# A change to a kernel

A Trainium2 kernel in raw Bass. Each change is traced through the code before it is run; then its result is given, and at the end why.

## The inputs

From the reference program:

~~~python
D_MODEL = 1024
BATCH = 1
SEQ = 2048
DEPTH = 1
HEAD_DIM = 64
MIX_WIDTH = D_MODEL
RWKV_WIDTH = MIX_WIDTH // 2
ATTN_WIDTH = MIX_WIDTH - RWKV_WIDTH
RWKV_HEADS = RWKV_WIDTH // HEAD_DIM
ATTN_Q_HEADS = ATTN_WIDTH // HEAD_DIM
ATTN_KV_HEADS = 2
ATTN_GROUP = ATTN_Q_HEADS // ATTN_KV_HEADS
DECAY_LORA = 64
ICLR_LORA = 64
GATE_LORA = 128
N_DIRS = 2
WINDOW = 128
BLOCK = 128
REL_BUCKETS = 32
REL_MAX_DIST = 128
D_FF = ((8 * D_MODEL // 3 + 127) // 128) * 128
CONV_WIDTH = 3
NORM_EPS = 1e-6
LNX_EPS = 64e-5
RWKV_SPLITS = [RWKV_WIDTH, 2 * RWKV_WIDTH, 3 * RWKV_WIDTH,
               3 * RWKV_WIDTH + DECAY_LORA, 3 * RWKV_WIDTH + DECAY_LORA + ICLR_LORA]
RWKV_COLS = 3 * RWKV_WIDTH + DECAY_LORA + ICLR_LORA + GATE_LORA
KV_COLS = ATTN_KV_HEADS * HEAD_DIM
ATTN_COLS = ATTN_WIDTH + 2 * KV_COLS
N_IN = RWKV_COLS + ATTN_COLS
kernel_name = "hybrid_rwkv7_swa_convglu_encoder"
_drawn_inputs = setup_inputs
def setup_inputs(seed: int = 0) -> dict:
    key = jax.random.key(seed)
    ks = jax.random.split(key, 26)
    L, C = DEPTH, RWKV_WIDTH
    nrm = lambda k, shape, s: jax.random.normal(k, shape, jnp.float32) * s
    return {
        "x": nrm(ks[0], (BATCH, SEQ, D_MODEL), 1.0),
        "g_mix": 1.0 + nrm(ks[1], (L, D_MODEL), 0.02),
        "w_in": nrm(ks[2], (L, D_MODEL, N_IN), D_MODEL ** -0.5),
        "mu_prev": jax.random.uniform(ks[3], (L, RWKV_COLS), jnp.float32, 0.0, 0.5),
        "mu_next": jax.random.uniform(ks[4], (L, RWKV_COLS), jnp.float32, 0.0, 0.5),
        "w0": jax.random.uniform(ks[5], (L, N_DIRS, C), jnp.float32, -6.5, -1.0),
        "w2": nrm(ks[6], (L, N_DIRS, DECAY_LORA, C), 0.1),
        "a0": nrm(ks[7], (L, N_DIRS, C), 0.3),
        "a2": nrm(ks[8], (L, N_DIRS, ICLR_LORA, C), 0.5 * ICLR_LORA ** -0.5),
        "g2": nrm(ks[9], (L, GATE_LORA, C), GATE_LORA ** -0.5),
        "k_k": 0.85 + nrm(ks[10], (L, C), 0.05),
        "k_a": 1.0 + nrm(ks[11], (L, C), 0.05),
        "r_k": nrm(ks[12], (L, RWKV_HEADS, HEAD_DIM), 0.1),
        "lnx_w": 1.0 + nrm(ks[13], (L, C), 0.02),
        "lnx_b": nrm(ks[14], (L, C), 0.01),
        "q_gain": 1.0 + nrm(ks[15], (L, HEAD_DIM), 0.02),
        "k_gain": 1.0 + nrm(ks[16], (L, HEAD_DIM), 0.02),
        "rel_bias": nrm(ks[17], (REL_BUCKETS, ATTN_Q_HEADS), 0.3),
        "sink": nrm(ks[18], (L, ATTN_Q_HEADS), 0.5),
        "w_out": nrm(ks[19], (L, MIX_WIDTH, D_MODEL), MIX_WIDTH ** -0.5),
        "g_ffn": 1.0 + nrm(ks[20], (L, D_MODEL), 0.02),
        "w_up": nrm(ks[21], (L, D_MODEL, 2 * D_FF), D_MODEL ** -0.5),
        "conv_w": nrm(ks[22], (L, CONV_WIDTH, 2 * D_FF), CONV_WIDTH ** -0.5),
        "conv_b": nrm(ks[23], (L, 2 * D_FF), 0.01),
        "w_down": nrm(ks[24], (L, D_FF, D_MODEL), D_FF ** -0.5),
    }
def setup_inputs(seed=0):
    import zlib
    import numpy as np
    out = dict(_drawn_inputs(seed))
    spreads = {}
    factors = {'g_mix': 3.504,
     'w2': 4.276,
     'lnx_w': 28.062,
     'lnx_b': 60.821,
     'q_gain': 8.0,
     'k_gain': 8.0,
     'rel_bias': 7.87,
     'sink': 8.0,
     'g_ffn': 12.647,
     'conv_b': 24.917}
    for name, (base, spread) in spreads.items():
        noise = np.random.default_rng([zlib.crc32(name.encode()), seed]).standard_normal(out[name].shape)
        drawn = base * np.exp(spread * noise) if base else spread * noise
        out[name] = __import__('jax').numpy.asarray(drawn.astype(out[name].dtype))
    for name, factor in factors.items():
        out[name] = (out[name] * factor).astype(out[name].dtype)
    return out
~~~

## The kernel

This version passes the check below. Parts that the changes do not touch are left out, as marked.

~~~python
from contextlib import ExitStack
import numpy as np
import concourse.bass as bass
from concourse import mybir
ALU = mybir.AluOpType
ACT = mybir.ActivationFunctionType
AX_X = mybir.AxisListType.X
F32 = mybir.dt.float32
F32R = mybir.dt.float32r
P = 128
T = 2048
DM = 1024
KD = DM // P
NT = 512
TN = T // NT
HD = 64
RW = 512
RU = RW // P
# ... lines 19 to 61 left out
def prime(eng, sems):
    for s in sems:
        eng.sem_inc(s, 1)
# ... lines 65 to 127 left out
def start_block(nc, K):
    with ExitStack() as ctx:
# ... lines 130 to 144 left out
        def loaded(eng, n):
            if n == 0:
                eng.wait_ge(S["const_in"], 32)
            eng.wait_ge(S[f"x_in{n}"], 16 * KD if n == 0 else 16)
# ... lines 149 to 188 left out
def attn_project_block(nc, K):
    with ExitStack() as ctx:
# ... lines 191 to 206 left out
        with nc.Block() as block:
# ... lines 208 to 214 left out
            def _(pe):
                def sums(g):
# ... lines 217 to 228 left out
                for m in range(QK + 1):
                    for n in range(TN):
# ... lines 231 to 243 left out
                        if 1 <= g <= VG:
                            sums(g - 1)
# ... lines 246 to 248 left out
            STEPS = TN - 1 + KD
            product_done = lambda g: g // TN * STEPS + (g % TN + 1 if g % TN < TN - 1 else STEPS)
            @block.scalar
            def _(act):
# ... lines 253 to 256 left out
                def split(m):
                    act.wait_ge(S["w_in"], 16 * m + 16)
                    for k in range(KD):
                        if m >= 1:
                            act.wait_ge(S["projected"], (m - 1) * STEPS + TN - 1 + k + 1)
# ... lines 262 to 305 left out
def end_phase(nc, sems):
    nc.clear_and_free_semaphores(list(sems.values()))
    nc.all_engine_barrier()
def attention_block(nc, K):
    HH = AH // 2
    with ExitStack() as ctx:
# ... lines 312 to 334 left out
        def wait(eng, name, value):
            if not isinstance(value, int) or value > 0:
                eng.wait_ge(S[name], value)
        def item(b, h):
            return (b, h) if h >= 0 else (b - 1, h + AH)
        def blocks(eng, body):
            body(0)
            body(1)
            with eng.Fori(2, NB - 1) as b:
                body(b)
            body(NB - 1)
        with nc.Block() as block:
# ... lines 347 to 360 left out
            def _(pe):
# ... lines 362 to 396 left out
                def slot(b, h, scores=True):
                    if scores:
                        score(b, h)
                    for lag, stage in ((2, turn), (3, weigh)):
                        if has(item(b, h - lag)[0]) and (scores or h - lag < 0):
                            stage(*item(b, h - lag))
# ... lines 403 to 408 left out
            def _(act):
                act.wait_ge(S["q_zeroed"], 1)
                def stage(b, j):
                    rows = slice(HD * j, HD * j + HD)
                    wait(act, "scored", b * AH - AH + HH * j + HH)
                    nc.scalar.activation(q_heads[rows, HH * j:HH * j + HH, :],
                                         K.qk[rows, 0:HH, bass.ds(b * P, P)], ACT.Copy,
                                         scale=HD ** -0.5).then_inc(S[f"q_staged{j}"], 1)
# ... lines 417 to 431 left out
                def body(b):
                    lo, hi = window(b)
                    for h in range(AH):
# ... lines 435 to 442 left out
                        if h == 1:
                            if has(b - 1):
                                sink_exp(b - 1, 1)
                                stage(b, 1)
                        if h == 5:
                            sink_exp(b, 0)
                            if not (isinstance(b, int) and b == NB - 1):
                                stage(b + 1, 0)
                        if h == 6 and has(b - 1):
                            copy_out(b - 1)
                stage(0, 0)
                stage(0, 1)
# ... lines 455 to 512 left out
def rwkv_project_block(nc, K):
    RKV = 3 * RU
    with ExitStack() as ctx:
# ... lines 516 to 530 left out
        with nc.Block() as block:
# ... lines 532 to 549 left out
            def pairs(eng, tile):
                for b in range(2):
                    tile(0, b, True, False)
                with eng.Fori(1, R_TILES // 2 - 1) as i:
# ... lines 554 to 634 left out
def gates_block(nc, K):
    CN = NT // L
    with ExitStack() as ctx:
# ... lines 638 to 652 left out
        done = lambda eng, name, n: eng.wait_ge(S[name], n + 2)
        free = lambda eng, name, n: eng.wait_ge(S[name], n + 1)
        def over(eng, body):
            with eng.Fori(0, TN // 2) as i:
# ... lines 657 to 750 left out
def recurrence_block(nc, K):
# ... lines 752 to 755 left out
    with ExitStack() as ctx:
# ... lines 757 to 819 left out
        def done(eng, name, d, c, j=0, per=1):
            eng.wait_ge(S[name][d], c * per + j + 2)
        def free(eng, name, d, c, j=0, per=1):
            eng.wait_ge(S[name][d], c * per + j + 1)
        def start_transpose(eng, tt, d, c):
            done(eng, "asb", d, c)
            eng.wait_ge(S["dm"][d], c * ND + 1)
            tt(DT[d][:, :, :], a_low[d][:, :, :], over_units(mask_of("pair_low2")), ALU.mult).then_inc(
                S["dt0"][d], 1)
            done(eng, "dt0", d, c)
            tt(DT[d][:, :, :], DT[d][:, :, :], over_units(K.const("ident")), ALU.add).then_inc(
                S["dt1"][d], 1)
        def chunks(eng, prep0, main):
            prep0(0)
            with eng.Fori(0, LAST) as c:
# ... lines 835 to 1111 left out
                        done(dve, "ab", d, c)
                        free(dve, "u", d, c)
                        tt(halves2(D[d]), twice(B1[:, :, 0:L]), blocks2(mask_of("pair_up2")),
                           ALU.mult).then_inc(S["d0"][d], 1)
                        done(dve, "d0", d, c)
                        tt(D[d][:, :, :], D[d][:, :, :], ident, ALU.add).then_inc(S["d1"][d], 1)
                        free(dve, "y", d, c)
                        tt(halves2(rb_bd[d]), twice(B1[:, :, L:]), blocks2(mask_of("incl2")),
                           ALU.mult).then_inc(S["rb"][d], 1)
                        done(dve, "ak", d, c)
                        tt(halves2(rk_bd[d]), twice(B2[:, :, L:]), blocks2(mask_of("incl2")),
                           ALU.mult).then_inc(S["rk"][d], 1)
                        free(dve, "x", d, c)
                        tt(halves2(ak_bd[d]), twice(B2[:, :, 0:L]), blocks2(mask_of("strict2")),
                           ALU.mult).then_inc(S["akb"][d], 1)
                        if d == 1:
                            start_transpose(dve, tt, d, c)
                    for d in range(2):
                        done(dve, "bt", d, c)
                        free(dve, "h", d, c)
                        nc.vector.tensor_copy(btok_bd[d][:, :, :], bank[d][1][:, :, :]).then_inc(
                            S["bb"][d], 1)
                    for l in range(ND):
                        for d in range(2):
                            done(dve, "dm", d, c, l, ND)
                            tt(D[d][:, :, :], bank[d][1][:, :, :], D[d][:, :, :], ALU.add).then_inc(
                                S["dup"][d], 1)
                        if l < NT_:
                            for d in range(2):
                                done(dve, "dtm", d, c, l, NT_)
                                tt(DT[d][:, :, :], bank[d][2][:, :, :], DT[d][:, :, :], ALU.add).then_inc(
                                    S["dtup"][d], 1)
                        if nxt:
                            for d in range(2):
                                if l == 0:
                                    prep_scan(c + 1, d)
                                if l == ND - 1:
                                    prep_scaled(c + 1, d)
                    for d in range(2):
                        done(dve, "u", d, c)
                        free(dve, "y", d, c)
                        tt(us[d][:, :, :], bank[d][0][:, :, :], xs[d][:, :, :], ALU.add).then_inc(S["uc"][d], 1)
                    for d in range(2):
                        done(dve, "y", d, c)
                        to = K.y[:, :, tokens(c, d)]
                        done(dve, "h", d, c)
                        tt(H[d][:, :, :], bank[d][1][:, :, :], H[d][:, :, :], ALU.add).then_inc(
                            S["h1"][d], 1)
                        for rows, cols in HALVES:
                            op = tt(to[rows], turn(bank[d][2][rows, :, cols], d), to[rows], ALU.add)
                        op.then_inc(S["y_add"][d], 1)
                        done(dve, "h1", d, c)
                        done(dve, "dec_live", d, c)
                        tt(H[d][:, :, :], H[d][:, :, :],
                           dec_live[d][:, :].unsqueeze(2).to_broadcast([P, RU, P]), ALU.mult).then_inc(
                            S["h2"][d], 1)
                def prep0(c):
                    for f in (prep_scan, prep_scaled):
                        for d in range(2):
                            f(c, d)
                chunks(dve, prep0, main)
        end_phase(nc, {(n, d): s[d] for n, s in S.items() for d in range(2)} | {"i": init})
def finish_rwkv_block(nc, K):
    STEPS = TN * RU
    with ExitStack() as ctx:
        sb = lambda n, s: ctx.enter_context(nc.sbuf_tensor("finish_" + n, s, F32))
        ps = lambda n, s: ctx.enter_context(nc.psum_tensor("finish_" + n, s, F32))
        S = semaphores(nc, ctx, "finish", [
            "mean", "square_mean", "dot", "gate", "centred", "norm0", "key3", "bonus", "with_bonus", "done",
            "squared", "log", "inv", "norm1", "key1", "key0", "key2", "attn_in", "w_in", "rkv_in0",
            "rkv_in1", "rest"])
        rkv = sb("rkv", [P, 2, NT // L, 3 * RU, L])
        icl = sb("icl", [P, 2, 2, NT // L, RU, L])
        g2 = sb("g2", [P, RW])
        yc, sq, inv, z, key, bonus = (sb(n, [P, 2, NT]) for n in ("yc", "sq", "inv", "z", "key", "bonus"))
        rest = sb("rest", [P, RU])
        p_mean, p_var, p_dot, p_gate = (ps(n, [P, 2, NT]) for n in ("p_mean", "p_var", "p_dot", "p_gate"))
        by_chunk = lambda ap: ap.rearrange("p (c t) -> p c t", t=L)
        def done(eng, name, g):
            if g >= 0:
# ... lines 1192 to 1197 stand in the diff
                        n, u = step // RU, step % RU
                        stage(step, step % 2, n, n % 2, u)
        toks = lambda n: slice(n * NT, (n + 1) * NT)
        loaded = lambda eng, n: eng.wait_ge(S[f"rkv_in{n % 2}"], 48 * (n // 2 + 1))
        with nc.Block() as block:
            @block.sync
            def _(sp):
                for n in range(TN):
                    at = slice(n * (NT // L), (n + 1) * (NT // L))
                    for name in ("bonus", "key3", "key2", "key0"):
                        done(sp, name, (n - 1) * RU - 1)
                    sp.dma_start(rkv[:, n % 2].rearrange("p c m t -> p c (m t)"),
                                 K.rkv.rearrange("c p m t -> p c (m t)")[:, at, :]).then_inc(
                        S[f"rkv_in{n % 2}"], 16)
                    for d in range(2):
                        g = GATES.index(f"iclr{d}") * RU * L
                        sp.dma_start(icl[:, n % 2, d].rearrange("p c m t -> p c (m t)"),
                                     K.gates.rearrange("c p m t -> p c (m t)")[:, at, g:g + RU * L]).then_inc(
                            S[f"rkv_in{n % 2}"], 16)
                    if n == 0:
                        sp.dma_start(g2[:, :], K.d["g2"]).then_inc(S["w_in"], 16)
                sp.dma_start(K.attn[:, :, :], K.attn_out).then_inc(S["attn_in"], 16)
                sp.wait_ge(S["attn_in"], 16)
            @block.tensor
            def _(pe):
                ones = K.const("heads_ones")
                def mean(g, b, n, nb, u):
                    done(pe, "centred", g - 2)
                    pe.matmul(p_mean[:, b], ones, K.y[:, u, toks(n)], start=True, stop=True).then_inc(
                        S["mean"], 1)
                def sums(g, b, n, nb, u):
                    done(pe, "squared", g)
                    done(pe, "log", g - 2)
                    pe.matmul(p_var[:, b], ones, sq[:, b], start=True, stop=True).then_inc(
                        S["square_mean"], 1)
                    done(pe, "key3", g)
                    done(pe, "bonus", g - 2)
                    pe.matmul(p_dot[:, b], ones, key[:, b], start=True, stop=True).then_inc(S["dot"], 1)
                    if g == 0:
                        pe.wait_ge(S["w_in"], 16)
# ... lines 1238 to 1244 stand in the diff
                act.wait_ge(S["rest"], 1)
                def key_and_square(g, b, n, nb, u):
                    done(act, "key0", g)
                    nc.scalar.activation(key[:, b], key[:, b], ACT.Identity, scale=K.vec("k_a", u),
                                         bias=rest[:, u:u + 1]).then_inc(S["key1"], 1)
                    done(act, "centred", g)
                    done(act, "square_mean", g - 2)
                    nc.scalar.activation(sq[:, b], yc[:, b], ACT.Square).then_inc(S["squared"], 1)
                def inverse_root(g, b, n, nb, u):
                    done(act, "square_mean", g)
                    done(act, "norm0", g - 2)
                    nc.scalar.activation(inv[:, b], p_var[:, b], ACT.Ln, scale=1.0 / HD,
                                         bias=K.vec("ln_eps")).then_inc(S["log"], 1)
                    done(act, "log", g)
                    nc.scalar.activation(inv[:, b], inv[:, b], ACT.Exp, scale=-0.5).then_inc(S["inv"], 1)
                def affine(g, b, n, nb, u):
                    done(act, "norm0", g)
                    nc.scalar.activation(z[:, b], z[:, b], ACT.Identity, scale=K.vec("lnx_w", u),
                                         bias=K.vec("lnx_b", u)).then_inc(S["norm1"], 1)
                steps(act, key_and_square, inverse_root, affine)
            @block.gpsimd
            def _(pool):
                tt = nc.gpsimd.tensor_tensor
                def iclr_sum(g, b, n, nb, u):
                    loaded(pool, n)
                    done(pool, "dot", g - 2)
                    tt(by_chunk(key[:, b]), icl[:, nb, 0, :, u, :], icl[:, nb, 1, :, u, :],
                       ALU.add).then_inc(S["key0"], 1)
                def times_k(g, b, n, nb, u):
# ... lines 1274 to 1293 stand in the diff
                    done(dve, "inv", g)
# ... lines 1295 to 1311 stand in the diff
    with ExitStack() as ctx:
        sb = lambda n, s, t=F32: ctx.enter_context(nc.sbuf_tensor("out_" + n, s, t))
        S = semaphores(nc, ctx, "out", ["w_in0", "w_in1", "x_in", "w_hi", "w_lo", "mix_hi", "mix_lo",
                                        "summed", "added", "saved"])
        w = sb("w", [P, 2, 2, KD, P])
        w_hi = sb("w_hi", [P, 2, 2, P], F32R)
        w_lo = sb("w_lo", [P, 2, 2, P], F32R)
        mix_hi = sb("mix_hi", [P, 2, T], F32R)
        mix_lo = sb("mix_lo", [P, 2, T], F32R)
        xt = sb("xt", [P, 2, T])
        p_o = ctx.enter_context(nc.psum_tensor("out_p", [P, 2, TN, NT], F32))
        mix = lambda k: K.y[:, k] if k < RU else K.attn[:, k - RU]
        steps = [(mp, k) for mp in range(MP) for k in range(KD)]
        with nc.Block() as block:
            @block.sync
            def _(sp):
                def save(mp):
                    for i in range(2):
                        sp.wait_ge(S["added"], (2 * mp + i + 1) * TN)
                        sp.dma_start(K.x2_dram[2 * mp + i], K.x2[:, 2 * mp + i]).then_inc(S["saved"], 16)
                for mp in range(MP):
                    if mp >= 2:
                        sp.wait_ge(S["w_lo"], (mp - 1) * KD)
                    for i in range(2):
                        sp.dma_start(w[:, mp % 2, i], K.d["w_out"][2 * mp + i]).then_inc(
                            S[f"w_in{mp % 2}"], 16)
                    if mp >= 1:
                        save(mp - 1)
                    sp.dma_start(xt[:, :, :], K.d["xT"][:, 2 * mp:2 * mp + 2, :]).then_inc(S["x_in"], 16)
                save(MP - 1)
                sp.wait_ge(S["saved"], 16 * KD)
            @block.tensor
            def _(pe):
                for g, (mp, k) in enumerate(steps):
                    b = g % 2
                    pe.wait_ge(S["w_lo"], g + 1)
                    pe.wait_ge(S["mix_lo"], g + 1)
                    for i in range(2):
                        for n in range(TN):
                            if k == 0 and mp >= 1:
                                pe.wait_ge(S["added"], ((mp - 1) * 2 + i) * TN + n + 1)
                            toks = slice(n * NT, (n + 1) * NT)
                            product(pe, p_o[:, i, n], w_hi[:, b, i], w_lo[:, b, i], mix_hi[:, b, toks],
                                    mix_lo[:, b, toks], k == 0, k == KD - 1).then_inc(S["summed"], 1)
            SUMS = 2 * TN
            @block.scalar
            def _(act):
                for g, (mp, k) in enumerate(steps):
                    b = g % 2
                    if g >= 2:
                        act.wait_ge(S["summed"], (g - 1) * SUMS)
                    act.wait_ge(S[f"w_in{mp % 2}"], 32 * (mp // 2 + 1))
                    nc.scalar.copy(w_hi[:, b], w[:, mp % 2, :, k]).then_inc(S["w_hi"], 1)
                    nc.scalar.copy(mix_hi[:, b], mix(k)).then_inc(S["mix_hi"], 1)
            @block.vector
            def _(dve):
                def split(g):
                    mp, k = steps[g]
                    b = g % 2
                    dve.wait_ge(S["w_hi"], g + 1)
                    nc.vector.tensor_tensor(w_lo[:, b], w[:, mp % 2, :, k], w_hi[:, b].bitcast(F32),
                                            ALU.subtract).then_inc(S["w_lo"], 1)
                    dve.wait_ge(S["mix_hi"], g + 1)
                    nc.vector.tensor_tensor(mix_lo[:, b], mix(k), mix_hi[:, b].bitcast(F32),
                                            ALU.subtract).then_inc(S["mix_lo"], 1)
                split(0)
                for g, (mp, k) in enumerate(steps):
                    if g + 1 < len(steps):
                        split(g + 1)
                    if k == KD - 1:
                        dve.wait_ge(S["x_in"], 16 * (mp + 1))
                        for i in range(2):
                            for n in range(TN):
                                dve.wait_ge(S["summed"], g * SUMS + i * TN + n + 1)
                                toks = slice(n * NT, (n + 1) * NT)
                                nc.vector.tensor_tensor(K.x2[:, 2 * mp + i, toks], p_o[:, i, n], xt[:, i, toks],
                                                        ALU.add).then_inc(S["added"], 1)
        end_phase(nc, S)
def second_norm_block(nc, K):
    with ExitStack() as ctx:
# ... lines 1392 to 1396 left out
        programs = norm_programs(K, S, lambda k, n: K.x2[:, k, n * NT:(n + 1) * NT], lambda eng, n: None,
# ... lines 1398 to 1409 left out
def up_block(nc, K):
    with ExitStack() as ctx:
# ... lines 1412 to 1426 left out
        def pairs(eng, body):
            with eng.Fori(0, FT - 1) as j:
                body(j, False)
            body(FT - 1, True)
        with nc.Block() as block:
# ... lines 1432 to 1451 left out
            def _(pe):
                prime(pe, [S[n] for n in by_pe])
                def body(j, last):
                    for half, c in enumerate("gv"):
# ... lines 1456 to 1465 left out
            def _(act):
# ... lines 1467 to 1474 left out
                def body(j, last):
                    for half, c in enumerate("gv"):
# ... lines 1477 to 1492 left out
            def _(dve):
# ... lines 1494 to 1502 left out
                def body(j, last):
                    for half, c in enumerate("gv"):
# ... lines 1505 to 1525 left out
def down_block(nc, K):
    SLOTS = FT // 2
    with ExitStack() as ctx:
# ... lines 1529 to 1543 left out
        def quarters(eng, body):
            with eng.Fori(0, TN - 1) as n:
# ... lines 1546 to 1738 left out
~~~

## The check

Each version is built for the chip and then run in the instruction-level simulator with its race detector on. The run must end, and the outputs must be finite and agree with the reference within bounds. A version can fail by a data race, a semaphore race, a deadlock, NaN or inf, wrong values, a read of memory that it has not written, or a refusal by the build. The simulator fills memory that was never written with NaN and refuses most reads of bytes that still belong to an earlier tile. The race detector takes semaphore waits and drains, with what follows from them, as order. Queue order serves between TensorE's matmuls and transposes, except in the row-tile case below; on another engine it does not order a compute instruction's write after an earlier compute instruction's read, whatever the distance. It also counts as data races, when nothing orders them, two engines on one PSUM bank and 32-partition quadrant, reads included; two matmuls from different row tiles of one tiling mode into one bank and quadrant; and two Pool instructions in which different Q7 cores both read or both write the same 16 partitions, the cores being counted from each operand's start partition. A wait on an engine's compute instruction covers its earlier compute instructions. Most reads of SBUF or PSUM bytes last written under another tensor's name are refused, padding included.

## Change 1, to the kernel above

~~~diff
--- before.py
+++ after.py
@@ -1192,6 +1192,13 @@
                 eng.wait_ge(S[name], g + 1)
         def steps(eng, *stages):
             for g in range(STEPS + len(stages) - 1):
+                for lag, stage in reversed(list(enumerate(stages))):
+                    if 0 <= g - lag < STEPS:
+                        step = g - lag
+                        n, u = step // RU, step % RU
+                        stage(step, step % 2, n, n % 2, u)
+        def stepsA(eng, *stages):
+            for g in range(STEPS + len(stages) - 1):
                 for lag, stage in enumerate(stages):
                     if 0 <= g - lag < STEPS:
                         step = g - lag
@@ -1238,7 +1245,7 @@
                     done(pe, "done", g - 2)
                     pe.matmul(p_gate[:, b], g2[:, u * P:(u + 1) * P], K.xg[:, toks(n)], start=True,
                               stop=True).then_inc(S["gate"], 1)
-                steps(pe, mean, sums)
+                stepsA(pe, mean, sums)
             @block.scalar
             def _(act):
                 act.preload_act_table_set("natural_log_exp_and_others")
@@ -1274,20 +1281,20 @@
                     done(pool, "key1", g)
                     tt(by_chunk(key[:, b]), by_chunk(key[:, b]), rkv[:, nb, :, RU + u, :],
                        ALU.mult).then_inc(S["key2"], 1)
-                steps(pool, iclr_sum, times_k)
+                stepsA(pool, iclr_sum, times_k)
             @block.vector
             def _(dve):
                 nc.vector.tensor_scalar(rest[:, :], K.vec("k_a"), -2.0, 2.0, ALU.mult, ALU.add).then_inc(
                     S["rest"], 1)
                 tt = nc.vector.tensor_tensor
                 stt = nc.vector.scalar_tensor_tensor
-                def centre_and_key(g, b, n, nb, u):
+                def centre(g, b, n, nb, u):
                     done(dve, "mean", g)
                     done(dve, "squared", g - 2)
                     done(dve, "norm0", g - 2)
                     stt(out=yc[:, b], in0=p_mean[:, b], scalar=-1.0 / HD, in1=K.y[:, u, toks(n)],
                         op0=ALU.mult, op1=ALU.add).then_inc(S["centred"], 1)
-                def bonus_and_norm(g, b, n, nb, u):
+                def key_and_norm(g, b, n, nb, u):
                     done(dve, "key2", g)
                     stt(out=by_chunk(key[:, b]), in0=by_chunk(key[:, b]), scalar=K.vec("r_k", u),
                         in1=rkv[:, nb, :, u, :], op0=ALU.mult, op1=ALU.mult).then_inc(S["key3"], 1)
@@ -1295,17 +1302,17 @@
                     done(dve, "with_bonus", g - 2)
                     done(dve, "done", g - 2)
                     tt(z[:, b], yc[:, b], inv[:, b], ALU.mult).then_inc(S["norm0"], 1)
+                def bonus_and_gate(g, b, n, nb, u):
                     done(dve, "dot", g)
                     tt(by_chunk(bonus[:, b]), by_chunk(p_dot[:, b]), rkv[:, nb, :, 2 * RU + u, :],
                        ALU.mult).then_inc(S["bonus"], 1)
-                def gated(g, b, n, nb, u):
                     done(dve, "bonus", g)
                     done(dve, "norm1", g)
                     tt(z[:, b], z[:, b], bonus[:, b], ALU.add).then_inc(S["with_bonus"], 1)
                     done(dve, "with_bonus", g)
                     done(dve, "gate", g)
                     tt(K.y[:, u, toks(n)], z[:, b], p_gate[:, b], ALU.mult).then_inc(S["done"], 1)
-                steps(dve, centre_and_key, bonus_and_norm, gated)
+                steps(dve, centre, key_and_norm, bonus_and_gate)
         end_phase(nc, S)
 def out_project_block(nc, K):
     MP = KD // 2
~~~

### Trace

1. The hunks, in order.
   - `steps` in `finish_rwkv_block` now walks its stages from the highest lag down. A new `stepsA` holds the old ascending order.
   - PE: `stepsA(pe, mean, sums)`, so its order is as before. Banks `p_mean`, `p_var`, `p_dot`, `p_gate`.
   - Pool: `stepsA(pool, iclr_sum, times_k)`, order as before. Buffers `key`, `icl`, `rkv`.
   - ACT: `steps(act, key_and_square, inverse_root, affine)` keeps its text but is now reversed. Buffers `key`, `sq`, `inv`, `z`.
   - DVE: `centre_and_key` becomes `centre`. The stage with key3 and norm0 becomes `key_and_norm`. The `bonus` product moves from lag 1 to lag 2 into `bonus_and_gate`. The call uses the reversed `steps`.

2. Names and trips. `STEPS` is TN * RU = 16. PE and Pool run g = 0..16, ACT and DVE g = 0..17. With `0 <= g - lag < STEPS`, every stage gets steps 0..15 once each. At trip i the orders are:
   - PE: mean(i), sums(i-1).
   - Pool: iclr_sum(i), times_k(i-1).
   - ACT: affine(i-2), inverse_root(i-1), key_and_square(i).
   - DVE: bonus_and_gate(i-2), key_and_norm(i-1), centre(i).

   Each semaphore still rises in step order from one engine, so `wait_ge(S[name], g + 1)` keeps its meaning. No count changes.

3. Does the first round start? DVE trip 0 is centre(0), needing mean(0), which PE issues with no wait on a negative step. ACT trip 0 is key_and_square(0), needing key0(0) from Pool trip 0 and centred(0). DVE trip 1 begins with key_and_norm(0). It needs key2(0), which Pool issues at trip 1 after iclr_sum(1) (no dot wait, since g-2 = -1) once key1(0) is up. It also needs inv(0), from ACT trip 1 inverse_root(0). That needs square_mean(0), from PE trip 1 after mean(1), which has no wait. ACT issues inverse_root(0) ahead of key_and_square(1), so it does not wait for centred(1), which DVE now issues only after key_and_norm(0). Had ACT kept the old order, centred(1) and inv(0) would have waited on each other; the unchanged call text picks up the reversed `steps`, so that cycle is absent.

4. Does a middle trip, i = 6, close a cycle?
   - DVE bonus_and_gate(4) needs dot(4) and gate(4), from PE trip 5. Those need squared(4) (ACT trip 4), key3(4) (DVE trip 5), log(2), bonus(2) and done(2) (DVE trip 4). All are earlier.
   - It needs norm1(4), first on ACT trip 6. ACT trip 5 ends with key_and_square(5), which needs centred(5), the last item of DVE trip 5, already issued. key0(5) needs dot(3), from PE trip 4. norm0(4) is DVE trip 5.
   - DVE key_and_norm(5) needs key2(5), Pool trip 6, after iclr_sum(6), which needs dot(4), already up. key1(5) is ACT trip 5. It needs inv(5), ACT trip 6 after affine(4), through square_mean(5). PE trip 6 sends mean(6) on centred(4), then p_var(5) on squared(5), before its wait on key3(5). So inv(5) does not depend on key3(5).
   - DVE centre(6) needs mean(6), just covered, squared(4) and norm0(4). All are earlier.

   No dependency points to a later item.

5. The sync queue: can the load of n stall Pool? For n = 2 sync waits for bonus, key3, key2 and key0 of step 3. bonus(3) now comes at DVE trip 5 rather than trip 4. Pool first needs `loaded(pool, 2)` at iclr_sum(8), trip 8. DVE trip 5 needs Pool only through key2(4), Pool trip 5. For n = 3, bonus(7) is DVE trip 9 and Pool needs it at trip 12. The slack holds.

6. Last trips. At DVE trip 16: bonus_and_gate(14), key_and_norm(15), using PE trip 16 sums(15), Pool trip 16 times_k(15) and ACT trip 16 inverse_root(15). Trip 17 is bonus_and_gate(15), with norm1(15) from ACT trip 17. PE gate(15) waits for done(13), DVE trip 15. The run ends.

7. Is the moved `bonus` write ordered after the last reader of its slot? The reader of `bonus[:, b]` two steps back is with_bonus(g-2). The wait `done(dve, "with_bonus", g - 2)` stands in key_and_norm(g), DVE trip g+1, and the write comes at trip g+2 on the same queue. The wait therefore precedes it, and the read after it is guarded by `done(dve, "bonus", g)`. Its operand `rkv[:, nb, :, 2 * RU + u, :]` is loaded data: Pool waits for 48 counts before key0, and DVE waited for key2(g). Overwriting is held by sync's wait on bonus, which now covers the moved read since the increment moved with it.

8. `p_dot[:, b]`: its reader moved later. PE waits `done(pe, "bonus", g - 2)` before writing that slot, and DVE waits for dot(g). Each [P, 2, 512] fp32 PSUM tensor is two 2 KiB banks, so b selects the bank; the Trainium skill's PSUM page asks for guards per bank × quadrant, and these are. `p_gate` is held by done(g-2), `p_mean` by centred(g-2), `p_var` by log(g-2).

9. `z`: norm0(g) waits for with_bonus(g-2) and done(g-2). The first implies norm1(g-2), hence ACT's in-place pass. At DVE trip g+1 done(g-2) must already be issued: bonus_and_gate(g-2) was trip g. `yc`: centre(g) waits for squared(g-2) and norm0(g-2), both readers. norm0(g) reads what centre(g) wrote, ordered by inv ← log ← square_mean ← squared ← centred; the Vector page warns that queue order alone would not make such a read safe.

10. ACT buffers under the new order. `sq` write waits for square_mean(g-2). Ln into `inv` waits for norm0(g-2), and Exp waits for log(g). `key` passes Pool → ACT → Pool → DVE → PE through key0, key1, key2, key3, and Pool's next write waits for dot(g-2). All closed by explicit waits.

11. `K.y` final write: mean(g) was waited for in centre(g), and centre(g)'s own read is ordered by the chain in step 9. Later steps read other `u`, `toks(n)` columns. The product is read after with_bonus(g) and gate(g).

12. Forecast. No operand form, dtype or space changes, and the arithmetic is the same per step. The riskiest access is the moved `bonus` write together with the reversed DVE order. The first is closed by `done(dve, "with_bonus", g - 2)` in `key_and_norm`, the second by ACT running inverse_root(i-1) before key_and_square(i). A pass is expected.

Verdict before the run: it passes the check (chance of passing: 95 in 100).

### Result

The version passed the check.

## Why change 1 passed

A near version deadlocked:

~~~text
DeadlockException: Deadlock detected!
simulate(): machine quiescent with 30 timeline(s) still parked — deadlock:
  core 0 I-5843: parked on SemWait { wait: SyncWait { sync_type: semaphore, id: 107, ant_name: Some("finish_bonus"), wait_mode: sem_ge_imm, wait_value: Some(4), wait_reg: None }, receive_overhead_ns: 0 }
  core 0 I-5870: parked on SemWait { wait: SyncWait { sync_type: semaphore, id: 110, ant_name: Some("finish_squared"), wait_mode: sem_ge_imm, wait_value: Some(2), wait_reg: None }, receive_overhead_ns: 29 }
[cut]
~~~

From that version to this one:

~~~diff
--- before.py
+++ after.py
@@ -1269,5 +1269,5 @@
                     nc.scalar.activation(z[:, b], z[:, b], ACT.Identity, scale=K.vec("lnx_w", u),
                                          bias=K.vec("lnx_b", u)).then_inc(S["norm1"], 1)
-                stepsA(act, key_and_square, inverse_root, affine)
+                steps(act, key_and_square, inverse_root, affine)
             @block.gpsimd
             def _(pool):
~~~

The easiest place to break is the pairing of the ACT and DVE orders. In DVE trip 1, `key_and_norm(0)` now precedes `centre(1)` and stops at `done(dve, "inv", g)`. ACT must therefore issue `inverse_root(0)` before `key_and_square(1)`, whose `done(act, "centred", g)` needs `centre(1)`. `steps(act, key_and_square, inverse_root, affine)`, now descending, does that.

The near version had `stepsA(act, ...)`. There ACT waits for centred(1), which sits behind `key_and_norm(0)`, which waits for inv(0), which sits behind `key_and_square(1)` on ACT: a cycle.

The message does not print that pair, but its two waits fit. `finish_squared` at 2 is likely PE's `sums(1)`, since squared(1) never comes. `finish_bonus` at 4 is likely sync's wait before loading n = 2: step (2 - 1) * 4 - 1 = 3, so value 4.

The deciding rule comes from the code: each engine's instructions block at their waits in issue order. The moved `bonus` write stays safe through `done(dve, "with_bonus", g - 2)` in `key_and_norm`, one trip before it. `p_dot` is held by PE's `done(pe, "bonus", g - 2)`, whose increment moved with the read.

On a chip. No chip run of this version is shown, and a pass in the simulator leaves that open.

The trace in hindsight. Step 3 decided it: it ran trip 1 and stated that under the old ACT order "centred(1) and inv(0) would have waited on each other", which is the near version's cycle. Recounted: 16 steps, 18 trips on ACT and DVE, 17 on PE and Pool, sync's bonus wait on step 3 for n = 2 and step 7 for n = 3, `loaded` for n = 2 first at Pool trip 8. All agree with the code. The pass settles, for the simulator, the slack argued in step 5 and the slot reuse in steps 7 to 10. No step rested on left-out lines.

To carry over. When a software pipeline's stage order is reversed on one engine, run the first two trips of every engine that exchanges semaphores with it, and check that the producer each early stage waits for is not queued behind a stage that needs a later item of the reversed engine.
